# A change to a kernel

A Trainium2 kernel in raw Bass. Each change is traced through the code before it is run; then its result is given, and at the end why.

## The inputs

From the reference program:

~~~python
D_MODEL = 1024
BATCH = 1
SEQ = 512
DEPTH = 1
N_Q_HEADS = 8
N_KV_HEADS = 2
Q_PER_KV = N_Q_HEADS // N_KV_HEADS
HEAD_DIM = D_MODEL // 16
WINDOW = 128
BLOCK = 128
BRANCH_WIDTH = D_MODEL // 2
KV_WIDTH = N_KV_HEADS * HEAD_DIM
LRU_BLOCKS = 8
LRU_BLOCK_DIM = BRANCH_WIDTH // LRU_BLOCKS
CONV_WIDTH = 4
CONV_PAD = (2, 1)
LRU_C = 8.0
SSM_GROUP = 16
SSM_GROUPS = BRANCH_WIDTH // SSM_GROUP
SSM_STATE = 64
N_BRANCH = 3
IN_COLS = BRANCH_WIDTH + 2 * KV_WIDTH + 3 * BRANCH_WIDTH + N_BRANCH * D_MODEL
N_GROUPS = 4
EXPERTS_PER_GROUP = 4
TOP_K = 2
D_EXPERT = D_MODEL // 4
NORM_EPS = 1e-6
MASK_VALUE = -1e30
kernel_name = 'hybrid_gated_swa_rglru_s5_hmoe'
~~~

The reference program's inputs, by name, type and shape:

~~~text
x: float32 [1, 512, 1024]
norm1_g: float32 [1, 1024]
w_in: float32 [1, 1024, 5376]
attn_sink: float32 [1, 8]
lru_conv_w: float32 [1, 4, 512]
lru_conv_b: float32 [1, 512]
lru_w_r: float32 [1, 2, 8, 64, 64]
lru_b_r: float32 [1, 2, 512]
lru_w_i: float32 [1, 2, 8, 64, 64]
lru_b_i: float32 [1, 2, 512]
lru_lambda: float32 [1, 2, 512]
ssm_a_re: float32 [1, 2, 32, 64]
ssm_a_im: float32 [1, 2, 32, 64]
ssm_log_step: float32 [1, 2, 32]
ssm_b_re: float32 [1, 2, 32, 64, 16]
ssm_b_im: float32 [1, 2, 32, 64, 16]
ssm_c_re: float32 [1, 32, 16, 64]
ssm_c_im: float32 [1, 32, 16, 64]
ssm_d: float32 [1, 512]
ssm_w_glu: float32 [1, 512, 1024]
ssm_b_glu: float32 [1, 1024]
w_branch: float32 [1, 3, 512, 1024]
w_out: float32 [1, 1024, 1024]
norm2_g: float32 [1, 1024]
moe_w_group: float32 [1, 1024, 4]
moe_b_group: float32 [1, 4]
moe_w_expert: float32 [1, 1024, 16]
moe_b_expert: float32 [1, 16]
moe_w1: float32 [1, 4, 4, 1024, 256]
moe_w3: float32 [1, 4, 4, 1024, 256]
moe_w2: float32 [1, 4, 4, 256, 1024]
final_norm_g: float32 [1024]
~~~

## The kernel

This version passes the check below. Parts that the changes do not touch are left out, as marked.

~~~python
import numpy as np
import concourse.bass as bass
from concourse import mybir
from contextlib import ExitStack
T, D = 512, 1024
P = 128
NT, KT = T // P, D // P
NQ, NKV, HD = 8, 2, 64
GQ = NQ // NKV
BW = D // 2
CT = BW // P
NBR = 3
# ... lines 13 to 19 left out
G, C, N = 32, 16, 64
L = 8
NC = T // L
GP = G // 2
E, FE, NGRP = 16, 256, 4
# ... lines 25 to 30 stand in the diff
K_ID, K_DIST, K_TRI, K_ONE, K_E128, K_REV, K_DLT, K_END = 0, 128, 512, 640, 768, 784, 800, 816
R_G1, R_CW, R_CB, R_BR, R_BI, R_LAM, R_BG, R_END = 0, 8, 24, 28, 36, 44, 52, 60
def constants():
    c = np.zeros((P, K_END), np.float32)
    p = np.arange(P)
# ... lines 36 to 40 left out
    c[:, K_E128:K_E128 + E] = np.arange(E) * P
    c[:, K_REV:K_REV + E] = E - np.arange(E)
# ... lines 43 to 46 left out
class Ring:
# ... lines 48 to 51 left out
    def index(self, key):
        return next(n for n, (k, _) in enumerate(self.jobs) if k == key)
    def emptied(self, n):
        by = self.jobs[n][1]
        return by, sum(1 for _, b in self.jobs[:n + 1] if b == by)
# ... lines 57 to 71 left out
    big, tp, sc = Ring(4), Ring(2), Ring(2)
# ... lines 73 to 141 left out
def hybrid_block(nc, x, norm1_g, w_in, attn_sink, conv_w, conv_b, w_r, b_r, w_i, b_i, lam,
# ... lines 143 to 147 left out
    MUL, ADD, SUB, MAX = ALU.mult, ALU.add, ALU.subtract, ALU.max
    BIG, TP, SC = plan()
    ORDER = gates_order()
    POOL_SPLITS = 12
    ctx = ExitStack()
    with ctx:
        def sb(name, shape, dt=f32):
            return ctx.enter_context(nc.sbuf_tensor(name, shape, dt))
        def sem(name):
            return ctx.enter_context(nc.semaphore(name))
# ... lines 158 to 162 left out
        NSLOT = MAXR * ROUND
# ... lines 164 to 166 left out
        HS = SLAB // 2
# ... lines 168 to 171 left out
        with ExitStack() as early:
            hnh = early.enter_context(nc.sbuf_tensor("hnh", [P, KT, T], f32r))
            hnl = early.enter_context(nc.sbuf_tensor("hnl", [P, KT, T], f32r))
            wplain = early.enter_context(nc.sbuf_tensor("wplain", [P, WP, HS], f32))
            wraw = early.enter_context(nc.sbuf_tensor("wraw", [P, WR, HS], f32))
            wh = early.enter_context(nc.sbuf_tensor("wh", [P, 2, HS], f32r))
# ... lines 178 to 183 stand in the diff
        late = sb("late", [P, 2176])
        xrp = sb("xrp", [P, CT * (T + CONV - 1)])
        xc = sb("xc", [P, CT * T])
        r1 = sb("r1", [P, 6 * SLAB])
        X = sb("X", [P, 4 * GP * (NC + 1)])
# ... lines 189 to 199 left out
        ntot = sb("ntot", [1, 1], i32)
        ident = cst[:, K_ID:K_ID + P]
        xt = r1[:, 0:4096].rearrange("p (t d) -> p t d", t=NT)
        xs = r1[:, 4096:8192].rearrange("p (t d) -> p t d", t=NT)
# ... lines 204 to 223 left out
        qT = r1[:, 0:2048].rearrange("p (a t) -> p a t", a=GQ)
        kT = r1[:, 2048:2560]
        vS = r1[:, 2560:3072].rearrange("p (a t) -> p a t", a=NT)
        btab = r1[:, 3072:6144].rearrange("p (h k) -> p h k", h=NQ)
        prs = [a.rearrange("p (h k) -> p h k", h=GQ) for a in (late[:, 0:1536], r1[:, 6144:7680])]
        x2 = r1[0:NC, 6144:7168].rearrange("p (g j c) -> p g j c", g=8, j=L)
        pT = r1[:, 9216:10752].rearrange("p (k q) -> p k q", k=3)
        prows = r1[0:R_END, 11264:11264 + P]
        srows = r1[0:96, 11392:11392 + P]
        lstep = r1[0:96, 11520:11522]
        s5p = r1[:, 11522:11618]
        cs = r1[:, 11618:11682].rearrange("p (i g) -> p i g", i=2)
        s5t = r1[:, 11776:12288].rearrange("p (i g) -> p i g", i=16)
        cp = r1[:, 0:4608].rearrange("p (b d g m) -> p b d g m", b=2, d=4, g=4)
        tmpC, tmpD = r1[:, 4608:5184], r1[:, 5184:5760]
        kx = r1[0:2 * C, 5760:6720].rearrange("p (g m) -> p g m", g=4)
        y1 = r1[:, 6720:7232].rearrange("p (g k) -> p g k", g=8)
        y2 = r1[0:NC, 7232:8256].rearrange("p (j g c) -> p j g c", j=L, g=8)
        mms = [(late[:, 0:1024], late[:, 1024:2048], r1[:, 8256:9280], r1[:, 9280:10304])[i]
# ... lines 243 to 245 left out
        bbd = xrp[:, 1024:1536].rearrange("p (d g h c) -> p d g h c", d=4, g=4, h=2)
        g2b, fgb = X[:, 0:1024], X[:, 1024:2048]
        wge = X[:, 2048:2208].rearrange("p (k c) -> p k c", k=KT)
        bge = X[:, 2208:2228]
        blank = X[:, 2240:2368].bitcast(i32).rearrange("p (n c) -> p n c", c=2)
# ... lines 251 to 257 stand in the diff
        yb = U[:, :].rearrange("p (b d) -> p b d", b=2)
        ssq, rstd = sm[:, 0:4], sm[:, 4:8]
        sink = sm[:, 8:16]
        cl = sm[:, 16:24]
        am, anm, aes, asum, ard = [sm[:, 24 + 8 * i:32 + 8 * i].rearrange("p (b h) -> p b h", b=2)
# ... lines 263 to 265 left out
        rs = [xc[:, 768 + 4 * i:772 + 4 * i] for i in range(16)]
        rg = [xc[:, 832 + 16 * i:848 + 16 * i].rearrange("p (t e) -> p t e", t=NT) for i in range(8)]
        banks = {"big": [ctx.enter_context(nc.psum_tensor(f"big{i}", [P, 512], f32)) for i in range(4)],
                 "tp": [ctx.enter_context(nc.psum_tensor(f"tp{i}", [P, 512], f32)) for i in range(2)],
                 "sc": [ctx.enter_context(nc.psum_tensor(f"sc{i}", [P, 512], f32)) for i in range(2)]}
        rings = {"big": BIG, "tp": TP, "sc": SC}
        full = {r: sem(f"{r}_full") for r in rings}
        free = {(r, by): sem(f"{r}_emptied_{by}") for r in rings for by in "av"}
        cst_in, prow_in, srow_in, x_in = sem("cst_in"), sem("prow_in"), sem("srow_in"), sem("x_in")
        early_in, lru_w_in, late_in = sem("early_in"), sem("lru_w_in"), sem("late_in")
        raw_in, plain_in, last_in = ([sem(f"{name}_in{i}") for i in range(n)]
                                     for name, n in (("raw", WR), ("plain", WP), ("last", WL)))
        x_hi = sem("x_hi")
        hi_ready, lo_pool, lo_dve = sem("hi_ready"), sem("lo_pool"), sem("lo_dve")
        dve_step, act_step, pool_step = sem("dve_step"), sem("act_step"), sem("pool_step")
        squares, mean_ready, root_ready, xs_ready = sem("squares"), sem("mean_ready"), sem("root_ready"), sem("xs_ready")
        step_exp, srows_ready, s5_arg, s5_act, s5_tab = sem("step_exp"), sem("srows_ready"), sem("s5_arg"), sem("s5_act"), sem("s5_tab")
        cl_arg, cl_exp, cl_ready = sem("cl_arg"), sem("cl_exp"), sem("cl_ready")
        pad_zero, x_zero, dskip_in = sem("pad_zero"), sem("x_zero"), sem("dskip_in")
        conv_done, btab_ready = sem("conv_done"), sem("btab_ready")
        lru_ta, lru_q, lru_s, lru_out = sem("lru_ta"), sem("lru_q"), sem("lru_s"), sem("lru_out")
        s_max, s_exp, s_prob, pv_done = sem("s_max"), sem("s_exp"), sem("s_prob"), sem("pv_done")
        gate_used = sem("gate_used")
        yg_in = [sem(f"yg_in{t}") for t in range(NT)]
        wn_ready, scan_mul, scan_add = sem("wn_ready"), sem("scan_mul"), sem("scan_add")
        bbd_zero, bbd_ready, cp_ready, kx_ready, mm_in = sem("bbd_zero"), sem("bbd_ready"), sem("cp_ready"), sem("kx_ready"), sem("mm_in")
        glu_ready, x_again, x1_sq, x1_root, h2_ready, h2_out = sem("glu_ready"), sem("x_again"), sem("x1_sq"), sem("x1_root"), sem("h2_ready"), sem("h2_out")
        pool_pass, logits_done = sem("pool_pass"), sem("logits_done")
# ... lines 294 to 301 stand in the diff
        w_in_v = w_in.rearrange("(k p) c -> p k c", p=P)
        w_glu_v = w_glu.rearrange("(k p) c -> p k c", p=P)
        w_out_v = w_out.rearrange("(k p) c -> p k c", p=P)
        raw_slabs, plain_slabs, last_slabs = [], [], []
        def in_slab(key, col):
# ... lines 307 to 347 left out
        def split_lo(eng, tensor_tensor, m):
            eng.wait_ge(hi_ready, m + 1)
            tensor_tensor(wl[:, m % 2, :], wraw[:, m % WR, :], wh[:, m % 2, :].bitcast(f32), SUB).then_inc(lo_done(m)[0], 1)
# ... lines 351 to 365 left out
        def slab_last_job(key):
            if key[0] == "p":
                return BIG.index(("p", key[1], 2 * key[2] + 1))
            if key[0] == "wo":
                return BIG.index(("wo", NT - 1, key[1]))
            if key[0] == "z":
                return BIG.index(("z0", key[1]))
            return BIG.index(key)
        block = ctx.enter_context(nc.Block())
        @block.sync
        def _(sp):
            for t in range(NT):
                sp.dma_start(xt[:, t, :], x[t * P:(t + 1) * P, :]).then_inc(x_in, 16)
            def load_slab(slabs, n, slots, ring, done):
                for shape, src in slabs[n][1]:
                    sp.dma_start(shape(ring[:, n % slots, :]), src).then_inc(done[n % slots], 16)
            def load_plain(n):
                if n >= WP:
                    sp.wait_ge(full["big"], slab_last_job(plain_slabs[n - WP][0]) + 1)
                load_slab(plain_slabs, n, WP, wplain, plain_in)
            for m, key in enumerate(ORDER):
                if m >= WR:
                    sp.wait_ge(*lo_done(m - WR))
# ... lines 389 to 391 left out
            for n in range(len(last_slabs)):
                if n < WL:
                    if n == 0:
                        sp.wait_ge(full["big"], BIG.index(("p", 0, KT - 1)) + 1)
                    if n == WP:
                        sp.wait_ge(full["big"], BIG.index(("g", 2, KT - 1)) + 1)
                else:
                    sp.wait_ge(full["big"], slab_last_job(last_slabs[n - WL][0]) + 1)
                load_slab(last_slabs, n, WL, wlate, last_in)
# ... lines 401 to 425 stand in the diff
            pairs = pair_rows.rearrange("(t p c) d -> t p c d", p=P, c=2)
            for t in range(NT):
                for c in range(2):
                    sp.dma_start(pair[c][:, t, :], pairs[t, :, c, :]).then_inc(yg_in[t], 16)
            for t in range(NT):
                sp.wait_ge(out_ready, t + 1)
                sp.dma_start(out[t * P:(t + 1) * P, :], xres[:, t, :]).then_inc(out_in, 16)
            sp.wait_ge(out_in, 16 * NT)
        @block.gpsimd
        def _(pool):
# ... lines 436 to 443 left out
            for m in range(POOL_SPLITS):
                split_lo(pool, nc.gpsimd.tensor_tensor, m)
                if m == 1:
                    pool.wait_ge(full["tp"], TP.index(("x", KT - 1)) + 1)
# ... lines 448 to 451 left out
            pool.wait_ge(full["tp"], TP.index(("c", 1)) + 1)
            for ct in range(CT):
                if ct:
                    pool.wait_ge(full["tp"], TP.index(("w", ct - 1, 3)) + 1)
                tv = [t.rearrange("p (g j c) -> p g j c", g=4, j=L) for t in (tmpA, tmpB)]
                for d in range(2):
# ... lines 458 to 463 left out
                    dst = [wn[:, 2 * d + r].rearrange("p g (j c) -> p g j c", j=L) for r in range(2)]
# ... lines 465 to 469 left out
                    nc.gpsimd.tensor_tensor(dst[1], tv[0], tv[1], ADD).then_inc(wn_ready, 1)
                    pool.wait_ge(wn_ready, 2 * ct + d + 1)
            pool.wait_ge(*emptied("sc", ("st", KT - 1)))
            with pool.Fori(1, NC - 1, 2) as s0:
                for h in range(2):
                    s = s0 + h
                    now = Xv[:, :, :, bass.ds(s, 1)].rearrange("p d g s -> p d (g s)")
                    nxt = Xv[:, :, :, bass.ds(s + 1, 1)].rearrange("p d g s -> p d (g s)")
                    nxtd = Xd[:, :, :, :, bass.ds(s + 1, 1)].rearrange("p d r g s -> p d r (g s)")
# ... lines 479 to 490 left out
            pool.wait_ge(full["tp"], TP.index(("y3", CT - 1)) + 1)
# ... lines 492 to 494 left out
            pool.dma_start(wge[:, :, NGRP:NGRP + E], w_expert.rearrange("(k p) c -> p k c", p=P)).then_inc(late_in, 16)
            pool.dma_start(bge[:, 0:NGRP], b_group.partition_broadcast(P)).then_inc(late_in, 16)
            pool.dma_start(bge[:, NGRP:NGRP + E], b_expert.partition_broadcast(P)).then_inc(late_in, 16)
            nc.gpsimd.memset(blank[:, :, 0:1], 0).then_inc(zero_ready, 1)
            nc.gpsimd.memset(blank[:, :, 1:2], 2 * T).then_inc(zero_ready, 1)
# ... lines 500 to 505 stand in the diff
                    pool.indirect_dma_start(slot_table, bass.IndirectOffsetOnAxis(ap=slot_i[:, c, t:t + 1], axis=0),
                                            tok[:, c, t, :], None).then_inc(slot_out, 16)
            pool.wait_ge(slot_out, 16 * 2 * NT)
            pool.wait_ge(h2_out, 16 * NT)
            pool.wait_ge(n_ready, 1)
            rest = pool.value_load(ntot[0:1, 0:1], min_val=E - 4, max_val=MAXR * E - 4)
            def gather(i, h, b):
                pool.dma_start(idx[:, b, :], slot_table[bass.ds(i * P, P), :]).then_inc(idx_in, 16)
                pool.wait_ge(idx_in, i * 16 + 16)
                pool.sem_inc(pool_pass, 1)
                pool.indirect_dma_start(xg[:, h, :], None, hn2_rows,
                                        bass.IndirectOffsetOnAxis(ap=idx[:, b, 0:1], axis=0)).then_inc(xg_in[h], 16)
            def scatter(i, h, b):
# ... lines 519 to 521 left out
                pool.indirect_dma_start(pair_rows, bass.IndirectOffsetOnAxis(ap=idx[:, b, 1:2], axis=0), yb[:, h, :], None,
# ... lines 523 to 525 left out
            with pool.Fori(0, rest, 4) as g:
                for j in range(4):
                    pool.wait_ge(xg_turned, g + (j + 1))
                    gather(g + (j + 2), j % 2, (j + 2) % 4)
                    scatter(g + j, j % 2, j)
            for j in range(4):
                if j < 2:
                    pool.wait_ge(xg_turned, rest + (j + 1))
                    gather(rest + (j + 2), j % 2, (j + 2) % 4)
                scatter(rest + j, j % 2, j)
        @block.tensor
        def _(pe):
            mmul = nc.tensor.matmul
# ... lines 539 to 687 left out
            def ssm_products(ct):
# ... lines 689 to 691 left out
                for g in (0, 2, 4, 6, 1, 3, 5, 7):
                    if g < 2:
                        bank = pe_bank(pe, "big", ("y1", ct, g))
                    dst = bank[:, (g // 2) * NC:(g // 2 + 1) * NC]
# ... lines 696 to 744 left out
            def logits(t):
                for half in range(2):
                    pe.wait_ge(*emptied("tp", ("h2", t, half)))
                for k in range(KT):
                    ins = mmul(lb[:, t * (NGRP + E):(t + 1) * (NGRP + E)], h2T[:, t % 2, k, :], wge[:, k, :],
                               start=(k == 0), stop=(k == KT - 1))
                ins.then_inc(full["sc"] if t == NT - 1 else logits_done, 1)
            for t in range(NT):
                for h in range(2):
                    bank = pe_bank(pe, "big", ("wo", t, h))
                    for k in range(KT):
                        w = plain_weights(("wo", h, k // 2)).rearrange("p (k c) -> p k c", k=2)
                        ins = mmul(bank[:, :], mixed[:, k, t * P:(t + 1) * P], w[:, k % 2, :],
# ... lines 758 to 771 left out
            for t in range(NT + 1):
                for i in range(min(t + 1, NT)):
                    m = K_TRI if i == t else K_ONE
                    ins = mmul(rb[:, t * E:(t + 1) * E], cst[:, m:m + P], rt[7][:, i, :],
                               start=(i == 0), stop=(i == min(t, NT - 1)))
            ins.then_inc(full["sc"], 1)
            pe.wait_ge(n_ready, 1)
            rest = pe.value_load(ntot[0:1, 0:1], min_val=E - 4, max_val=MAXR * E - 4)
# ... lines 780 to 802 stand in the diff
                    ins = turn(banks["sc"][1][:, k * P:(k + 1) * P], hh[:, h, k * P:(k + 1) * P])
                ins.then_inc(hT_full, 1)
                pe.wait_ge(ew_in[3 * h + 2], (i + (2 - h)) * 8)
                pe.wait_ge(hT_ready, i + 1)
# ... lines 807 to 813 stand in the diff
                                   start=(k == 0), stop=(k == 1))
                ins.then_inc(y_full, 1)
            turn_rows(0, 0, True)
            hidden(0, 0, True)
            turn_rows(1, 1, False)
# ... lines 819 to 823 left out
            with pe.Fori(3, rest + 3, 2) as g:
# ... lines 825 to 828 left out
            turn_rows(rest + 3, 1, False)
            outputs(rest + 2, 0, False)
            hidden(rest + 3, 1, False)
            outputs(rest + 3, 1, False)
        @block.scalar
        def _(act_e):
            steps = [0]
            fn = nc.scalar.activation
# ... lines 837 to 848 left out
            for row, rows, src in ((R_G1, KT, norm1_g.rearrange("(r p) -> r p", p=P)),
# ... lines 850 to 855 left out
                load(prows[row:row + rows, :], src).then_inc(prow_in, 16)
            load(sink, attn_sink.partition_broadcast(P)).then_inc(prow_in, 16)
            load(dskip[:, :], d_skip.rearrange("(g q) -> q g", q=2 * C), allow_slow_non_contiguous=True).then_inc(dskip_in, 16)
            for w, src in enumerate((w_r, w_i)):
                for h in range(2):
                    for d in range(2):
                        load(wri[h * LB:(h + 1) * LB, w, d],
                             src[d].rearrange("(c h) i j -> h i c j", h=2)[h]).then_inc(lru_w_in, 16)
            for r, src in enumerate((b_re, b_im)):
                for d in range(2):
                    load(bin_[:, r, d * GP:(d + 1) * GP, :],
                         src[d].rearrange("(g h) n c -> (h n) g c", h=2)).then_inc(early_in, 16)
            for r, src in enumerate((c_re, c_im)):
                for h in range(2):
                    load(crow[:, r, :, h, :], src.rearrange("(t g) c n -> (g c) t n", t=CT)).then_inc(early_in, 16)
            for t in range(NT):
                act_e.wait_ge(x_in, 16 * NT)
                fn(act[:, t * D:(t + 1) * D], xt[:, t, :], ACT.Square, accum_out=ssq[:, t:t + 1]).then_inc(squares, 1)
            act_e.wait_ge(mean_ready, 1)
            fn(rstd, ssq, ACT.Sqrt).then_inc(root_ready, 1)
            act_e.wait_ge(srow_in, 16 * 3)
            fn(lstep[64:96, :], lstep[64:96, :], ACT.Exp).then_inc(step_exp, 1)
# ... lines 878 to 880 left out
            def split_hi(m):
                if m < len(ORDER):
                    act_e.wait_ge(raw_in[m % WR], slab_count(raw_slabs, m, WR))
                    fn(wh[:, m % 2, :], wraw[:, m % WR, :], ACT.Copy).then_inc(hi_ready, 1)
# ... lines 885 to 888 left out
            for k in range(KT):
                bank = full_bank(act_e, "tp", ("x", k))
                fn(hnh[:, k, :], bank[:, :], ACT.Identity, scale=prm[:, R_G1 + k:R_G1 + k + 1]).then_inc(x_hi, 1)
# ... lines 892 to 894 left out
            fn(lt[:, 1, :], lt[:, 0, :], ACT.Exp).then_inc(cl_exp, 1)
            act_e.wait_ge(s5_arg, 1)
            fn(s5t[:, 1, :], s5t[:, 0, :], ACT.Exp).then_inc(s5_act, 1)
            act_e.wait_ge(s5_arg, 2)
            fn(cs[:, :, :], s5t[:, 2:4, :], ACT.Sin).then_inc(s5_act, 1)
# ... lines 900 to 905 left out
            for ct in range(CT):
                for half in range(2):
                    if ct:
                        act_e.wait_ge(full["tp"], TP.index(("U", ct - 1)) + 1)
# ... lines 910 to 912 left out
            def softmax_exp(u):
# ... lines 914 to 919 left out
                fn(aes[:, b, :], aes[:, b, :], ACT.Exp).then_inc(s_exp, 1)
            act_e.wait_ge(cl_ready, 1)
            for ct in range(CT):
# ... lines 923 to 928 left out
                if ct:
                    act_e.wait_ge(full["sc"], SC.index(("st", 2 * ct - 1)) + 1)
# ... lines 931 to 943 left out
                for f, dst in ((ACT.Tanh, l_v), (ACT.Exp, l_a)):
                    for d in range(2):
                        fn(dst[:, d, :], l_r[:, d, :], f, scale=cl[:, d * CT + ct:d * CT + ct + 1]).then_inc(lru_ta, 1)
                act_e.wait_ge(lru_q, ct + 1)
                fn(l_q[:, :, :], l_v[:, :, :], ACT.Sqrt).then_inc(lru_s, 1)
            def gate(b, d):
                n = gate_n[0]
                gate_n[0] += 1
                if b == 2:
                    dst = sgate[:, d, :]
                else:
                    if n >= 2:
                        act_e.wait_ge(gate_used, n - 1)
                    dst = gbuf[:, n % 2, :]
# ... lines 958 to 961 left out
            for d in range(KT):
                if d + 1 < KT:
                    softmax_exp(d + 1)
                for k in range(0, key_blocks(d // 2)[1], 2):
                    if d:
                        act_e.wait_ge(full["big"], BIG.index(("pv", d - 1)) + 1)
# ... lines 968 to 977 left out
            def ssm_products(ct):
                for h in range(2):
                    bank = full_bank(act_e, "big", ("y1", ct, h))
                    if ct:
                        act_e.wait_ge(full["tp"], TP.index(("y2", ct - 1, 1)) + 1)
                    emptying("big", fn(y1.rearrange("p (g h) k -> p g h k", h=2)[:, :, h, :],
                                       bank[:, 0:4 * NC].rearrange("p (g k) -> p g k", g=4), ACT.Copy))
            def ssm_to_channels(ct):
                bank = full_bank(act_e, "tp", ("y3", ct))
                emptying("tp", fn(xcv[:, ct, :].rearrange("p (k j) -> p j k", j=L),
                                  bank[:, :].rearrange("p (j k) -> p j k", j=L), ACT.Gelu_apprx_tanh))
            steps_of = {"M": ssm_matrices, "Y1": ssm_products, "Y3": ssm_to_channels}
            for b in (0, 2):
                for d in range(KT):
                    gate(b, d)
                    for step, ct in SSM_STEPS.get((b, d), []):
                        if step in steps_of:
                            steps_of[step](ct)
            for n in range(CT):
# ... lines 997 to 1001 left out
                emptying("big", fn(gbuf[:, n % 2, :], bank[:, :], ACT.Sigmoid, bias=prm[:, R_BG + CT + n:R_BG + CT + n + 1]))
            def h2_turned(t):
# ... lines 1004 to 1006 left out
                emptying("tp", fn(h2T[:, t % 2, 0:4], bank[:, :].rearrange("p (k s) -> p k s", k=4), ACT.Copy))
            act_e.wait_ge(full["big"], BIG.index(("p", 2, KT - 1)) + 1)
            for t in range(NT):
                act_e.wait_ge(*emptied("big", ("wo", t, 1)))
                fn(act[:, t * D:(t + 1) * D], xres[:, t, :], ACT.Square, accum_out=ssq2[:, t:t + 1]).then_inc(x1_sq, 1)
                act_e.wait_ge(mean_ready, 2 + t)
                fn(rstd2[:, t:t + 1], ssq2[:, t:t + 1], ACT.Sqrt).then_inc(x1_root, 1)
# ... lines 1014 to 1030 stand in the diff
                    act_e.wait_ge(hh_ready, i - 1)
                fn(sg[:, h, :], banks["sc"][0][:, 0:FE], ACT.Silu).then_inc(silu_done, 1)
            def rows_done(i, h):
# ... lines 1034 to 1056 stand in the diff
                fn(act[:, t * D:(t + 1) * D], xres[:, t, :], ACT.Square, accum_out=ssq3[:, t:t + 1]).then_inc(out_sq, 1)
                act_e.wait_ge(mean_ready, 2 + NT + t)
                fn(rstd3[:, t:t + 1], ssq3[:, t:t + 1], ACT.Sqrt).then_inc(out_root, 1)
        @block.vector
        def _(dve):
# ... lines 1062 to 1078 left out
            emptying("tp", nc.vector.tensor_copy(s5p[:, :], bank[:, 0:96]))
            dve.wait_ge(*emptied("tp", "prm"))
            for k in range(KT):
                bank = full_bank(dve, "tp", ("x", k))
                dve.wait_ge(x_hi, k + 1)
                emptying("tp", stt(hnl[:, k, :], bank[:, :], prm[:, R_G1 + k:R_G1 + k + 1],
                                   hnh[:, k, :].bitcast(f32), MUL, SUB))
# ... lines 1086 to 1141 left out
            for lo, n, by in ((1, 1, 1), (1, 2, 2), (1, 4, 4)):
                xr_, xi_ = pw[:, 0, lo:lo + n, :], pw[:, 1, lo:lo + n, :]
                yr_, yi_ = bc(pw[:, 0, by, :], 1, n), bc(pw[:, 1, by, :], 1, n)
                dst = slice(lo + by, lo + by + n)
# ... lines 1146 to 1161 left out
            for r in range(2):
                bank = full_bank(dve, "tp", ("c", r))
                for h in range(2):
                    rows = slice(h * N, (h + 1) * N)
                    src = bank[rows, :].rearrange("p (g h c) -> p g h c", h=2, c=C)[:, :, h, :]
# ... lines 1167 to 1178 left out
                emptying("tp", nc.vector.tensor_copy(Uv[:, 8 * ct:8 * ct + 8, :].rearrange("p g k -> p (g k)"), bank[:, :]))
# ... lines 1180 to 1182 left out
            def softmax_max(u):
# ... lines 1184 to 1187 left out
                for i in range(GQ):
                    bank = full_bank(dve, "sc", ("s", u, i))
                    h = hk * GQ + i
                    if i == 0 and u >= 2:
                        dve.wait_ge(full["tp"], TP.index(("p", u - 2, key_blocks((u - 2) // 2)[1] - 1)) + 1)
                    emptying("sc", nc.vector.tensor_tensor_reduce(
                        out=prs[b][:, i, 0:n * P], in0=bank[:, 0:n * P], in1=btab[:, h, off:off + n * P], scale=1.0,
                        scalar=sink[:, h:h + 1], op0=ADD, op1=MAX, accum_out=am[:, b, i:i + 1]))
                dve.wait_ge(*emptied("sc", ("s", u, GQ - 1)))
                ts(anm[:, b, :], am[:, b, :], -1.0, None, MUL)
                tt(aes[:, b, :], sink[:, hk * GQ:(hk + 1) * GQ], am[:, b, :], SUB).then_inc(s_max, 1)
# ... lines 1199 to 1214 left out
                    emptying("sc", nc.vector.tensor_copy(Xv[:, :, 2 * d:2 * d + 2, 1:NC + 1],
                                                         bank[:, :].rearrange("p (q g k) -> p q g k", q=4, g=2)))
# ... lines 1217 to 1249 left out
            for d in range(KT):
# ... lines 1251 to 1253 left out
                for k in range(1, key_blocks(d // 2)[1], 2):
                    if d:
                        dve.wait_ge(full["big"], BIG.index(("pv", d - 1)) + 1)
                    bank = full_bank(dve, "tp", ("p", d, k))
                    emptying("tp", nc.vector.tensor_copy(pT[:, k, :], bank[:, :]))
# ... lines 1259 to 1262 left out
                emptying("big", nc.vector.tensor_copy(oatt[rows, :, (d // 2) * P:(d // 2 + 1) * P],
                                                      bank[rows, :].rearrange("p (i q) -> p i q", i=GQ)))
                gated(1, d)
            def c_powers(ct):
                b = ct % 2
                if ct >= 2:
                    dve.wait_ge(full["big"], BIG.index(("y1", ct - 2, 1)) + 1)
                tv = [t.rearrange("p (g j c) -> p g j c", g=4, j=L + 1) for t in (tmpC, tmpD)]
                for d in range(2):
# ... lines 1272 to 1282 left out
                    stt(cp[:, b, 2 * d + 1].rearrange("p g m -> p (g m)"), tmpC, -1.0, tmpD, MUL, SUB).then_inc(cp_ready, 1)
                    dve.wait_ge(cp_ready, 2 * ct + d + 1)
                if ct:
                    dve.wait_ge(full["sc"], SC.index(("kb", ct - 1)) + 1)
# ... lines 1287 to 1296 left out
                emptying("sc", nc.vector.tensor_copy(kx[:, :, 0:(L - 1) * C], kb[:, :, 0:(L - 1) * C]))
                dve.wait_ge(*emptied("sc", ("kb", ct)))
                tt(kx[:, :, (L - 1) * C:L * C], kx[:, :, (L - 1) * C:L * C], dd[:, 4 * ct:4 * ct + 4, :], ADD).then_inc(kx_ready, 1)
            def ssm_to_chunks(ct):
                for half in range(2):
                    if ct and half == 0:
                        dve.wait_ge(full["tp"], TP.index(("y3", ct - 1)) + 1)
                    bank = full_bank(dve, "tp", ("y2", ct, half))
                    emptying("tp", nc.vector.tensor_copy(
                        y2[:, :, 4 * half:4 * half + 4, :].rearrange("p j g c -> p g j c"),
                        bank[0:NC, :].rearrange("p (g j c) -> p g j c", g=4, j=L)))
# ... lines 1308 to 1335 left out
                emptying("tp", nc.vector.tensor_copy(h2T[:, t % 2, 4:8], bank[:, :].rearrange("p (k s) -> p k s", k=4)))
# ... lines 1337 to 1363 left out
            tt(rg[2], lgg, bc(rs[0], 2, NGRP), SUB).then_inc(w_arg, 1)
# ... lines 1365 to 1371 left out
            tt(rs[7], rs[4], rs[2], SUB).then_inc(w_arg, 1)
            tt(rt[7], rt[3], rt[5], ADD).then_inc(mask_ready, 1)
            dve.wait_ge(w_exp, 2)
            link(nc.vector.tensor_reduce(rs[9], rg[3], AX.X, ADD))
            link(ts(rs[10], rs[8], 1.0, None, ADD))
            link(tt(rs[10], rs[10], rs[9], MUL))
            link(nc.vector.reciprocal(rs[11], rs[10]))
            link(tt(rs[12], rs[11], rs[8], MUL))
            bank = full_bank(dve, "sc", "rank")
            link(nc.vector.tensor_copy(rt[8], bank[:, 0:NT * E].rearrange("p (t e) -> p t e", t=NT)))
            cnt = rs[13][0:1, 0:1]
            rounds = rs[14][0:1, 0:1]
            part = rs[15][0:1, 0:1]
            emptying("sc", nc.vector.tensor_reduce(cnt, bank[0:1, NT * E:(NT + 1) * E], AX.X, MAX))
# ... lines 1386 to 1388 left out
            for r in range(2, MAXR):
# ... lines 1390 to 1393 left out
            link(ts(rounds, rounds, float(E), -4.0, MUL, ADD))
            nc.vector.tensor_copy(ntot[0:1, 0:1], rounds).then_inc(n_ready, 1)
            link(tt(rt[8], rt[8], rt[9], ADD))
            link(tt(rt[8], rt[8], bc(cst[:, K_E128:K_E128 + E], 1, NT), ADD))
            for c, mask in enumerate((rt[3], rt[5])):
                link(tt(rt[10], rt[8], mask, MUL))
                link(nc.vector.tensor_reduce(rs[5], rt[10], AX.X, ADD))
                nc.vector.tensor_copy(slot_i[:, c, :], rs[5]).then_inc(slots_ready, 1)
# ... lines 1402 to 1411 stand in the diff
            def hidden_turned(i, h):
                dve.wait_ge(hT_full, i + 1)
                nc.vector.tensor_copy(hT[:, h].rearrange("p k s -> p (k s)"), banks["sc"][1][:, 0:2 * P]).then_inc(hT_ready, 1)
            def rows_done(i, h):
# ... lines 1416 to 1441 stand in the diff
                dve.wait_ge(yg_in[t], 32)
                for c in range(2):
                    src = pair[c][:, t, :]
                    ins = stt(xres[:, t, :], src, rs[11 + c][:, t:t + 1], xres[:, t, :], MUL, ADD)
                    if c:
# ... lines 1447 to 1458 left out
def kernel(**inputs):
# ... lines 1460 to 1462 left out
    for name in _LAYERED:
        a = np.asarray(inputs[name])[0]
        if name.startswith("moe_w") and a.ndim == 4:
            a = a.reshape((E,) + a.shape[2:])
# ... lines 1467 to 1470 left out
    ins, args = {}, []
# ... lines 1472 to 1479 left out
~~~

## The check

Each version is built for the chip and then run in the instruction-level simulator with its race detector on. The run must end, and the outputs must be finite and agree with the reference within bounds. A version can fail by a data race, a semaphore race, a deadlock, NaN or inf, wrong values, a read of memory that it has not written, or a refusal by the build. The simulator fills memory that was never written with NaN and refuses most reads of bytes that still belong to an earlier tile.

## Change 1, to the kernel above

~~~diff
--- before.py
+++ after.py
@@ -25,6 +25,8 @@
 SLAB = 2048
 ROUND = E * P
 MAXR = T // P
+KC = 4
+KC_K = KT // KC
 EPS = 1e-6
 NEG = -1e30
 SCALE = HD ** -0.5
@@ -178,6 +180,11 @@
             wl = early.enter_context(nc.sbuf_tensor("wl", [P, 2, HS], f32r))
         xres = sb("xres", [P, NT, D])
         h2 = sb("h2", [P, NT, D])
+        with ExitStack() as experts:
+            w13h = experts.enter_context(nc.sbuf_tensor("w13h", [P, 2, KT, FE], f32r))
+            w13l = experts.enter_context(nc.sbuf_tensor("w13l", [P, 2, KT, FE], f32r))
+            xgTh = experts.enter_context(nc.sbuf_tensor("xgTh", [P, 2, KT, P], f32r))
+            xgTl = experts.enter_context(nc.sbuf_tensor("xgTl", [P, 2, KT, P], f32r))
         wlate = sb("wlate", [P, WL, HS])
         mix = sb("mix", [P, NT * D])
         act = sb("act", [P, 2 * CT * T])
@@ -251,7 +258,8 @@
         h2T = late[:, 0:2048].rearrange("p (b k s) -> p b k s", b=2, k=KT)
         pair = (h2, mix[:, :].rearrange("p (t d) -> p t d", t=NT))
         xg = act[:, 0:2048].rearrange("p (b d) -> p b d", b=2)
-        xgT = act[:, 2048:4096].rearrange("p (b k s) -> p b k s", b=2, k=KT)
+        w13 = [r1[:, i * 2 * SLAB:(i + 1) * 2 * SLAB].rearrange("p (w k f) -> p w k f", w=2, k=KT) for i in range(2)]
+        w2s = [r1[:, (4 + i) * SLAB:(5 + i) * SLAB].rearrange("p (k f) -> p k f", k=2) for i in range(2)]
         sg = late[:, 0:512].rearrange("p (b f) -> p b f", b=2)
         hh = late[:, 512:1024].rearrange("p (b f) -> p b f", b=2)
         hT = late[:, 1024:1536].rearrange("p (b k s) -> p b k s", b=2, k=2)
@@ -294,8 +302,8 @@
         zero_ready, slot_zero, w_arg, w_exp = sem("zero_ready"), sem("slot_zero"), sem("w_arg"), sem("w_exp")
         mask_ready, n_ready, slots_ready, slot_out = sem("mask_ready"), sem("n_ready"), sem("slots_ready"), sem("slot_out")
         ew_in = [sem(f"ew_in{i}") for i in range(6)]
-        w13_used, w2_used, idx_in, xg_in = sem("w13_used"), sem("w2_used"), sem("idx_in"), [sem("xg_in0"), sem("xg_in1")]
-        xg_turned, xgT_a, xgT_v, hid_full, silu_done, hh_ready = sem("xg_turned"), sem("xgT_a"), sem("xgT_v"), sem("hid_full"), sem("silu_done"), sem("hh_ready")
+        w13_hi, w13_lo, w13_used, idx_in, xg_in = sem("w13_hi"), sem("w13_lo"), sem("w13_used"), sem("idx_in"), [sem("xg_in0"), sem("xg_in1")]
+        xg_turned, rows_hi, rows_lo, hid_full, silu_done, hh_ready = sem("xg_turned"), sem("rows_hi"), sem("rows_lo"), sem("hid_full"), sem("silu_done"), sem("hh_ready")
         hT_full, hT_ready, y_full, yb_a, yb_v = sem("hT_full"), sem("hT_ready"), sem("y_full"), sem("yb_a"), sem("yb_v")
         rows_out = [sem("rows_out0"), sem("rows_out1")]
         acc_ready, out_sq, out_root, out_ready, out_in = sem("acc_ready"), sem("out_sq"), sem("out_root"), sem("out_ready"), sem("out_in")
@@ -401,25 +409,36 @@
                 if n == WL - 1:
                     for t in range(NT):
                         sp.dma_start(xres[:, t, :], x[t * P:(t + 1) * P, :]).then_inc(x_again, 16)
-            def expert_weights(e, h):
-                for j, w in enumerate((w1, w3, w2)):
-                    k = KT if j < 2 else 2
-                    dst = r1[:, (3 * h + j) * SLAB:(3 * h + j + 1) * SLAB].rearrange("p (k f) -> p k f", k=k)
+            def expert_w13(e, h):
+                for j, w in enumerate((w1, w3)):
                     src = w[bass.ds(e, 1)].rearrange("o (k p) f -> p (o k) f", p=P)
-                    sp.dma_start(dst, src).then_inc(ew_in[3 * h + j], 16)
+                    sp.dma_start(w13[h][:, j], src).then_inc(ew_in[3 * h + j], 16)
+            def expert_w2(e, h):
+                src = w2[bass.ds(e, 1)].rearrange("o (k p) f -> p (o k) f", p=P)
+                sp.dma_start(w2s[h], src).then_inc(ew_in[3 * h + 2], 16)
             sp.wait_ge(full["tp"], TP.index(("y3", CT - 1)) + 1)
             for h in range(2):
-                expert_weights(h, h)
+                expert_w13(h, h)
+                expert_w2(h, h)
             for t in range(NT):
                 sp.wait_ge(h2_ready, t + 1)
                 sp.dma_start(hn2_rows[t * P:(t + 1) * P, :], h2[:, t, :]).then_inc(h2_out, 16)
+            sp.wait_ge(w13_lo, KC)
+            expert_w13(2, 0)
             sp.wait_ge(n_ready, 1)
             rest = sp.value_load(ntot[0:1, 0:1], min_val=E - 4, max_val=MAXR * E - 4)
-            with sp.Fori(2, rest + 4, 2) as g:
+            with sp.Fori(2, rest + 2, 2) as g:
                 for h in range(2):
-                    sp.wait_ge(hid_full, g + (h - 1))
+                    sp.wait_ge(w13_lo, (g + h) * KC)
+                    expert_w13((g + (h + 1)) % E, 1 - h)
                     sp.wait_ge(y_full, g + (h - 1))
-                    expert_weights((g + h) % E, h)
+                    expert_w2((g + h) % E, h)
+            sp.wait_ge(w13_lo, (rest + 2) * KC)
+            expert_w13(E - 1, 1)
+            sp.wait_ge(y_full, rest + 1)
+            expert_w2(E - 2, 0)
+            sp.wait_ge(y_full, rest + 2)
+            expert_w2(E - 1, 1)
             sp.wait_ge(rows_out[0], rest * 8 + 32)
             sp.wait_ge(rows_out[1], rest * 8 + 32)
             sp.wait_ge(n_ready, 1)
@@ -500,6 +519,11 @@
             pool.wait_ge(zero_ready, 2)
             pool.dma_start(slot_table[0:NSLOT].rearrange("(p n) c -> p n c", p=P), blank).then_inc(slot_zero, 16)
             pool.wait_ge(slot_zero, 16)
+            pool.wait_ge(full["big"], BIG.index(("wo", NT - 1, 1)) + 1)
+            for c in range(KC):
+                pool.wait_ge(w13_hi, c + 1)
+                nc.gpsimd.tensor_tensor(w13l[:, :, KC_K * c:KC_K * (c + 1)], w13[0][:, :, KC_K * c:KC_K * (c + 1)],
+                                        w13h[:, :, KC_K * c:KC_K * (c + 1)].bitcast(f32), SUB).then_inc(w13_lo, 1)
             pool.wait_ge(slots_ready, 2)
             for c in range(2):
                 for t in range(NT):
@@ -780,23 +804,22 @@
             def turn_rows(i, h, first):
                 pe.wait_ge(xg_in[h], (i + (2 - h)) * 8)
                 if not first:
-                    pe.wait_ge(xgT_a, i)
-                    pe.wait_ge(xgT_v, i)
+                    pe.wait_ge(rows_lo, i)
                 for k in range(KT):
                     ins = turn(banks["tp"][k // 4][:, (k % 4) * P:(k % 4 + 1) * P], xg[:, h, k * P:(k + 1) * P])
                 ins.then_inc(xg_turned, 1)
             def hidden(i, h, first):
-                pe.wait_ge(ew_in[3 * h], (i + (2 - h)) * 8)
-                pe.wait_ge(ew_in[3 * h + 1], (i + (2 - h)) * 8)
-                pe.wait_ge(xgT_a, i + 1)
-                pe.wait_ge(xgT_v, i + 1)
+                pe.wait_ge(rows_lo, i + 1)
                 if not first:
                     pe.wait_ge(hh_ready, i)
-                w = r1[:, 3 * h * SLAB:(3 * h + 2) * SLAB].rearrange("p (w k f) -> p k w f", w=2, k=KT)
-                for k in range(KT):
-                    ins = mmul(banks["sc"][0][:, :].rearrange("p (w f) -> p w f", w=2), xgT[:, h, k, :], w[:, k],
-                               start=(k == 0), stop=(k == KT - 1))
-                ins.then_inc(hid_full, 1)
+                bank = banks["sc"][0][:, :].rearrange("p (w f) -> p w f", w=2)
+                for c in range(KC):
+                    pe.wait_ge(w13_lo, i * KC + (c + 1))
+                    for k in range(KC_K * c, KC_K * (c + 1)):
+                        mmul(bank, xgTh[:, h, k, :], w13h[:, :, k], start=(k == 0), stop=False)
+                        mmul(bank, xgTh[:, h, k, :], w13l[:, :, k], start=False, stop=False)
+                        ins = mmul(bank, xgTl[:, h, k, :], w13h[:, :, k], start=False, stop=(k == KT - 1))
+                    ins.then_inc(hid_full if c == KC - 1 else w13_used, 1)
             def outputs(i, h, second):
                 pe.wait_ge(hh_ready, i + 1)
                 for k in range(2):
@@ -807,7 +830,7 @@
                 if not second:
                     pe.wait_ge(yb_a, i - 1)
                     pe.wait_ge(yb_v, i - 1)
-                w = r1[:, (3 * h + 2) * SLAB:(3 * h + 3) * SLAB].rearrange("p (k f) -> p k f", k=2)
+                w = w2s[h]
                 for q in range(2):
                     for k in range(2):
                         ins = mmul(banks["big"][2 * h + q][:, :], hT[:, h, k, :], w[:, k, q * 512:(q + 1) * 512],
@@ -1014,17 +1037,23 @@
                 if t:
                     h2_turned(t - 1)
             h2_turned(NT - 1)
-            act_e.wait_ge(w_arg, 1)
-            fn(rg[3], rg[2], ACT.Exp).then_inc(w_exp, 1)
-            act_e.wait_ge(w_arg, 2)
-            fn(rs[8], rs[7], ACT.Exp).then_inc(w_exp, 1)
-            act_e.wait_ge(n_ready, 1)
-            rest = act_e.value_load(ntot[0:1, 0:1], min_val=E - 4, max_val=MAXR * E - 4)
             def rows_in(i, h, second):
                 act_e.wait_ge(xg_turned, i + 1)
                 if not second:
                     act_e.wait_ge(hid_full, i - 1)
-                fn(xgT[:, h, 0:4, :], banks["tp"][0][:, :].rearrange("p (k s) -> p k s", k=4), ACT.Copy).then_inc(xgT_a, 1)
+                for q in range(2):
+                    fn(xgTh[:, h, 4 * q:4 * q + 4, :], banks["tp"][q][:, :].rearrange("p (k s) -> p k s", k=4),
+                       ACT.Copy).then_inc(rows_hi, 1)
+            def w13_parts(i, h, c, first=False):
+                if c == 0:
+                    act_e.wait_ge(ew_in[3 * h], (i + (2 - h)) * 8)
+                    act_e.wait_ge(ew_in[3 * h + 1], (i + (2 - h)) * 8)
+                if not first:
+                    if c == KC - 1:
+                        act_e.wait_ge(hid_full, i)
+                    else:
+                        act_e.wait_ge(w13_used, i * (KC - 1) + (c + 2 - KC))
+                fn(w13h[:, :, KC_K * c:KC_K * (c + 1)], w13[h][:, :, KC_K * c:KC_K * (c + 1)], ACT.Copy).then_inc(w13_hi, 1)
             def silu(i, h, second):
                 act_e.wait_ge(hid_full, i + 1)
                 if not second:
@@ -1034,23 +1063,32 @@
                 act_e.wait_ge(y_full, i + 1)
                 act_e.wait_ge(rows_out[h], (i - h) * 8)
                 fn(yb[:, h, 0:512], banks["big"][2 * h][:, :], ACT.Copy).then_inc(yb_a, 1)
+            act_e.wait_ge(w_arg, 1)
+            fn(rg[3], rg[2], ACT.Exp).then_inc(w_exp, 1)
+            act_e.wait_ge(w_arg, 2)
+            fn(rs[8], rs[7], ACT.Exp).then_inc(w_exp, 1)
+            for c in range(KC):
+                w13_parts(0, 0, c, first=True)
+            act_e.wait_ge(n_ready, 1)
+            rest = act_e.value_load(ntot[0:1, 0:1], min_val=E - 4, max_val=MAXR * E - 4)
             act_e.wait_ge(full["sc"], SC.index("rank") + 1)
-            rows_in(0, 0, True)
-            silu(0, 0, True)
-            rows_in(1, 1, True)
-            rows_done(0, 0)
-            silu(1, 1, True)
-            rows_in(2, 0, False)
-            rows_done(1, 1)
-            silu(2, 0, False)
+            def step(i, h, second, first=False, last=False):
+                rows_in(i, h, second)
+                if not first:
+                    rows_done(i - 1, 1 - h)
+                if not last:
+                    for c in range(KC - 1):
+                        w13_parts(i + 1, 1 - h, c)
+                silu(i, h, second)
+                if not last:
+                    w13_parts(i + 1, 1 - h, KC - 1)
+            step(0, 0, True, first=True)
+            step(1, 1, True)
+            step(2, 0, False)
             with act_e.Fori(3, rest + 3, 2) as g:
                 for i, h in ((g, 1), (g + 1, 0)):
-                    rows_in(i, h, False)
-                    rows_done(i - 1, 1 - h)
-                    silu(i, h, False)
-            rows_in(rest + 3, 1, False)
-            rows_done(rest + 2, 0)
-            silu(rest + 3, 1, False)
+                    step(i, h, False)
+            step(rest + 3, 1, False, last=True)
             rows_done(rest + 3, 1)
             for t in range(NT):
                 act_e.wait_ge(acc_ready, t + 1)
@@ -1402,10 +1440,15 @@
                 dve.wait_ge(slots_ready, c + 1)
             rest = dve.value_load(ntot[0:1, 0:1], min_val=E - 4, max_val=MAXR * E - 4)
             def rows_in(i, h, second):
-                dve.wait_ge(xg_turned, i + 1)
-                if not second:
-                    dve.wait_ge(hid_full, i - 1)
-                nc.vector.tensor_copy(xgT[:, h, 4:8, :], banks["tp"][1][:, :].rearrange("p (k s) -> p k s", k=4)).then_inc(xgT_v, 1)
+                for q in range(2):
+                    dve.wait_ge(rows_hi, i * 2 + (q + 1))
+                    ins = tt(xgTl[:, h, 4 * q:4 * q + 4, :], banks["tp"][q][:, :].rearrange("p (k s) -> p k s", k=4),
+                             xgTh[:, h, 4 * q:4 * q + 4, :].bitcast(f32), SUB)
+                ins.then_inc(rows_lo, 1)
+            def w13_parts(i, h, c):
+                dve.wait_ge(w13_hi, i * KC + (c + 1))
+                tt(w13l[:, :, KC_K * c:KC_K * (c + 1)], w13[h][:, :, KC_K * c:KC_K * (c + 1)],
+                   w13h[:, :, KC_K * c:KC_K * (c + 1)].bitcast(f32), SUB).then_inc(w13_lo, 1)
             def gated_hidden(i, h):
                 dve.wait_ge(silu_done, i + 1)
                 tt(hh[:, h, :], banks["sc"][0][:, FE:2 * FE], sg[:, h, :], MUL).then_inc(hh_ready, 1)
@@ -1416,26 +1459,24 @@
                 dve.wait_ge(y_full, i + 1)
                 dve.wait_ge(rows_out[h], (i - h) * 8)
                 nc.vector.tensor_copy(yb[:, h, 512:1024], banks["big"][2 * h + 1][:, :]).then_inc(yb_v, 1)
-            rows_in(0, 0, True)
-            gated_hidden(0, 0)
-            rows_in(1, 1, True)
-            hidden_turned(0, 0)
-            rows_done(0, 0)
-            gated_hidden(1, 1)
-            rows_in(2, 0, False)
-            hidden_turned(1, 1)
-            rows_done(1, 1)
-            gated_hidden(2, 0)
+            def step(i, h, second, first=False, last=False):
+                rows_in(i, h, second)
+                if not first:
+                    hidden_turned(i - 1, 1 - h)
+                    rows_done(i - 1, 1 - h)
+                if not last:
+                    for c in range(KC - 1):
+                        w13_parts(i + 1, 1 - h, c)
+                gated_hidden(i, h)
+                if not last:
+                    w13_parts(i + 1, 1 - h, KC - 1)
+            step(0, 0, True, first=True)
+            step(1, 1, True)
+            step(2, 0, False)
             with dve.Fori(3, rest + 3, 2) as g:
                 for i, h in ((g, 1), (g + 1, 0)):
-                    rows_in(i, h, False)
-                    hidden_turned(i - 1, 1 - h)
-                    rows_done(i - 1, 1 - h)
-                    gated_hidden(i, h)
-            rows_in(rest + 3, 1, False)
-            hidden_turned(rest + 2, 0)
-            rows_done(rest + 2, 0)
-            gated_hidden(rest + 3, 1)
+                    step(i, h, False)
+            step(rest + 3, 1, False, last=True)
             hidden_turned(rest + 3, 1)
             rows_done(rest + 3, 1)
             for t in range(NT):
~~~

### Trace

1. Hunks in order.
 - `KC = 4`, `KC_K = 2`.
 - A scoped `experts` stack: `w13h`, `w13l` (16 KiB per partition each), `xgTh`, `xgTl` (8 KiB each), released before `wlate`, `mix`, `act`.
 - `xgT` in `act` goes; `w13` views r1[0:8192], `w2s` views r1[8192:12288].
 - Semaphores `w13_hi`, `w13_lo`, `rows_hi`, `rows_lo` come; `w2_used`, `xgT_a`, `xgT_v` go.
 - SP splits expert loads. Pool makes the four low parts of item 0. PE does three products per k in `hidden`. ACT and DVE get `w13_parts` and `step`.

2. Does the overlay collide? `experts` is 48 KiB at the address where `wlate` starts. `mix` is 16 KiB and `act` follows. `xg` is `act[:, 0:2048]` and is live with the experts, so `wlate` must be at least 32 KiB, that is WL = 8 slots of 4 KiB. WL is in a left-out line. The loads show `n == 0` freeing on plain use and `n == WP` on raw use, so `wlate` covers the `wplain` and `wraw` slots. That fits WL = 8 but does not prove it; no printed line contradicts WL = 8.

3. Who last uses `wlate` and `mix`? The "wo" matmuls. ACT's first `w13h` write follows `act_e.wait_ge(*emptied("big", ("wo", t, 1)))` for t = 3. Pool has `pool.wait_ge(full["big"], BIG.index(("wo", NT - 1, 1)) + 1)`. DVE writes `xgTl` only after `rows_hi`, from ACT. At the end `pair[1]` reloads `mix` after `rows_out`, which follows `y_full` of the last item and so its `hidden`. The overlay closes in time.

4. Are the r1 loads right? Item 0 goes to `w13[0]`, item 1 to `w13[1]`, over the same 12288 columns as before and after the same y3 wait. Then `sp.wait_ge(w13_lo, KC)` precedes item 2 into slot 0. Four low parts mean that ACT and Pool have both read slot 0.
 - g=2, h=0: `w13_lo` 8, item 3 to slot 1; `y_full` 1, w2 of item 2 to slot 0.
 - h=1: `w13_lo` 12, item 4 to slot 0; `y_full` 2, w2 of item 3 to slot 1.
 - g=rest: items rest+1 and rest+2; w2 of rest and rest+1.
 - Tail: `w13_lo` (rest+2)*4 frees slot 1 for item rest+3; E-1 is right because rest+4 is a multiple of 16. The w2 tails E-2 and E-1 wait `y_full` rest+1 and rest+2.
 Each `ew_in` gets 16 per load, and (i+2-h)*8 gives 16, 16, 32, 32. Every count agrees.

5. Is `w13h` overwritten too early? PE increments `w13_used` on chunks 0 to 2 and `hid_full` on chunk 3. ACT for item 1 waits `i * (KC - 1) + (c + 2 - KC)`: 1, 2, 3 for c = 0, 1, 2, and `hid_full` 1 for c = 3. For item 9 the waits are 25, 26, 27, and items 0 to 7 gave 24, so 25 is item 8's chunk 0. DVE's `w13l` write follows `w13_hi`, hence the same PE chunk. Pool's read of a `w13h` chunk is finished before PE's `w13_lo` wait for that chunk. Closed by those lines.

6. Row parts. ACT writes `xgTh` half q from bank tp[q] with `rows_hi`, 2 per item. DVE waits `i*2+(q+1)` and reads the same bank only after ACT has; ACT is by then on the other bank, so no PSUM collision. PE's next turn waits `rows_lo` i, and DVE is strict FIFO, so the increment on q=1 covers q=0. Reuse of `xgTh[h]` waits `hid_full` i-1, which is item i-2. DVE's removed `hid_full` wait is carried by `rows_hi`.

7. Are the operands legal? ACT Copy into f32r and a SUB into f32r on Pool and DVE already occur for `wh`, `wl`, `hnl`. Pool touches only SBUF. The moving operand `w13h[:, :, k]` is 2 by 256, 512 columns, one bank. `start` is true only on the first product at k = 0, so one group accumulates 24 products. The Trainium skill says a second `first_mm` in a bank would clear the bits; there is none here. The omitted low-by-low term is small.

8. Is bank sc[0] free? `hidden` waits `hh_ready` i, and DVE's multiply follows `silu_done`, so both readers of i-1 are finished. For item 0, `rows_lo` 1 comes from DVE after its rank reads.

9. Can it lock up? ACT step(0): rows, item 1 chunks 0 to 2 (each needs a PE chunk of item 0, whose low parts Pool makes without DVE), silu, chunk 3. DVE mirrors that order. Step(1): ACT `rows_done(0)` needs `outputs(0)`, which needs `hT_ready` 1 from DVE `hidden_turned(0)`, after `rows_in(1)`, which needs ACT's rows, already issued. Some PE calls are left out, but the last ones run turn, outputs, hidden, as this needs. Item 2 chunk 0 needs `ew_in[0]` 32, loaded after `w13_lo` 4, and `w13_used` 4 from `hidden(1)`. Last: `step(rest + 3, ..., last=True)` makes no further parts; `w13_lo` ends at 4*(rest+4), enough for PE. Pool's low parts need SP's load and ACT's copies, before `n_ready` is needed. No cycle.

10. Two engines raise `w13_lo`: Pool 1 to 4, DVE from 5. Can DVE's fifth come before Pool's fourth? It needs `w13_hi` 5, then `w13_used` 1, then `rows_lo` 1, then `xg_in`, from Pool's gather. Pool issues that gather after its four subtractions. The skill calls the Pool queue strict FIFO but warns that the next Pool instruction is not held until the last completes, and Pool has no wait on `w13_lo`. The gather further depends on several completed DMAs (`slot_out`, `idx_in`), so in execution the subtractions are long finished. A strict detector might still object; the order is by Pool's stream, not by a wait.

11. Weighing: counts, buffers and banks close. The riskiest new access is the overwrite of `w13h` chunks under PE, closed by `w13_used` and `hid_full`. Remaining doubts are the shared `w13_lo`, a possible semaphore race, and the hidden WL. Neither is shown to fail, so the forecast is a pass.

Verdict before the run: it passes the check (chance of passing: 66 in 100).

### Result

The version failed with a semaphore race.

~~~text
SemaphoreRace: DVE (I-5560) increments semaphore 196:w13_lo from 4 to 5 and is not ordered after SP (I-210)'s wait for it >= 4, which can be met by Pool (I-515) (incremented it to 2), Pool (I-517) (incremented it to 3), Pool (I-519) (incremented it to 4) and also by Pool (I-515) (incremented it to 2), Pool (I-517) (incremented it to 3) and this update: on hardware the wait may pass after either.
~~~

## Trying a fix

Step 10 found it: DVE I-5560 makes 5 while SP I-210 waits for 4, and Pool I-515, I-517 and I-519 (2 to 4) are ordered only by issue. Pool must wait for `KC` before its gathers, which DVE's fifth increment already needs.

~~~diff
--- before.py
+++ after.py
@@ -525,4 +525,5 @@
                 nc.gpsimd.tensor_tensor(w13l[:, :, KC_K * c:KC_K * (c + 1)], w13[0][:, :, KC_K * c:KC_K * (c + 1)],
                                         w13h[:, :, KC_K * c:KC_K * (c + 1)].bitcast(f32), SUB).then_inc(w13_lo, 1)
+            pool.wait_ge(w13_lo, KC)
             pool.wait_ge(slots_ready, 2)
             for c in range(2):
~~~

DVE's fifth increment needs `w13_used` 1, hence `rows_lo` 1 and Pool's gather, now issued after Pool has seen all four low parts complete. Thus it follows every increment that SP counts. The new wait needs only ACT's four copies, which Pool already awaits, so no cycle comes. No buffer or count changes. Later `w13_lo` increments are DVE's alone. The remaining risk is a second fault in the expert loop that this race hid. Chance of passing: 86 in 100.

The patched version passed the check.

The pass confirms that the added wait removes the reported race and brings no deadlock; the patched version was not run on a chip. It cures the fault and gives up only the overlap of Pool's last subtractions with issuing the slot scatters. "DVE's fifth increment" is DVE's first and the semaphore's fifth. "Pool must wait" is too strong: any wait for `KC` on the path to that increment would do. "needs only ACT's four copies" omits Pool's own four subtractions.

## Why change 1 failed

For a wait for at least a count, an increment that it did not count is safe when it is ordered after the wait or after the increments that the wait counted; DVE's had neither order. The Trainium skill's GPSIMD page adds that a Pool instruction's completion gates what waits on its semaphore, and does not hold back the next Pool instruction.

Before the change, SP's reload waited on `hid_full` and `y_full`, each raised by PE alone. Harm on a chip is unclear: the gather sits behind several DMA completions, so the bad interleaving is improbable, and no run shows it.

The trace in hindsight. Step 10 found the right place and named the two incrementers, then let it go: "in execution the subtractions are long finished". That is an argument from time, where the check asks for an order made by waits. The step itself had noted that "Pool has no wait on `w13_lo`" and that a strict detector might object. Step 11 then wrote that counts close and forecast a pass, with this race left as a remaining doubt.

Step 4 also fell short: "Four low parts mean that ACT and Pool have both read slot 0" takes the value 4 to be Pool's four, without asking who else increments. Step 5's claim that Pool's read of a chunk is over before PE's wait for that chunk passes has the same gap for chunks 1 to 3 of item 0: DVE's first increment needs only PE's chunk 0, so it could stand in for one of Pool's. Pool's four increments before any of DVE's would close it. The patched version supplies it.

To carry over. When a change lets two engines increment one semaphore, check for each wait on it that every increment which the wait does not count is ordered after that wait, or after the increments that it counts. A wait for the first engine's full count, on the path to the second engine's first increment, is one way to do it; queue position on Pool ahead of a DMA and long delays do not supply that order.
